# A change to a kernel

A Trainium2 kernel in raw Bass. Each change is traced through the code before it is run; then its result is given, and at the end why.

## The inputs

From the reference program:

~~~python
D_MODEL = 1024
BATCH = 1
SEQ = 256
DEPTH = 1
D_MIX = 2 * D_MODEL
EPS = 1e-6
NEG_INF = -1e30
ATT_WIDTH = D_MIX // 4
ATT_HEAD_DIM = 64
ATT_HEADS = ATT_WIDTH // ATT_HEAD_DIM
MOBA_BLOCK = 256
MOBA_TOPK = 3
MOBA_Q_CHUNK = 32
SSM_WIDTH = D_MIX // 2
SSM_HEAD_DIM = 64
SSM_HEADS = SSM_WIDTH // SSM_HEAD_DIM
SSM_GROUPS = 2
SSM_STATE = 128
SSM_CONV = 4
SSM_CHUNK = 128
SSM_CONV_DIM = SSM_WIDTH + 2 * SSM_GROUPS * SSM_STATE
MLSTM_WIDTH = D_MIX // 4
MLSTM_HEAD_DIM = 128
MLSTM_HEADS = MLSTM_WIDTH // MLSTM_HEAD_DIM
MLSTM_CONV = 4
MLSTM_CHUNK = 128
FFN_HIDDEN = 11 * D_MODEL // 4
FFN_CONV = 3
PROJ_SIZES = (ATT_WIDTH, ATT_WIDTH, ATT_WIDTH,
              SSM_WIDTH, SSM_CONV_DIM, SSM_HEADS,
              2 * MLSTM_WIDTH, MLSTM_WIDTH, MLSTM_WIDTH,
              MLSTM_HEADS, MLSTM_HEADS)
P_IN = sum(PROJ_SIZES)
kernel_name = "hybrid_moba_ssd_mlstm_convglu"
~~~

The reference program's inputs, by name, type and shape:

~~~text
x: float32 [1, 256, 1024]
norm1_w: float32 [1, 1024]
w_in: float32 [1, 1024, 6168]
q_norm_w: float32 [1, 64]
k_norm_w: float32 [1, 64]
ssm_conv_w: float32 [1, 4, 1536]
ssm_conv_b: float32 [1, 1536]
ssm_dt_bias: float32 [1, 16]
ssm_a_log: float32 [1, 16]
ssm_d: float32 [1, 16]
ssm_norm_w: float32 [1, 1024]
mlstm_conv_w: float32 [1, 4, 1024]
mlstm_conv_b: float32 [1, 1024]
mlstm_i_bias: float32 [1, 4]
mlstm_f_bias: float32 [1, 4]
mlstm_norm_w: float32 [1, 512]
w_out: float32 [1, 2048, 1024]
norm2_w: float32 [1, 1024]
ffn_w_up: float32 [1, 1024, 5632]
ffn_conv_w: float32 [1, 3, 2816]
ffn_conv_b: float32 [1, 2816]
ffn_w_down: float32 [1, 2816, 1024]
~~~

## The kernel

This version passes the check below. Parts that the changes do not touch are left out, as marked.

~~~python
from contextlib import ExitStack
import concourse.bass as bass
from concourse import mybir
F32 = mybir.dt.float32
F32R = mybir.dt.float32r
ACT = mybir.ActivationFunctionType
ALU = mybir.AluOpType
AX = mybir.AxisListType
P = 128
EPS = 1e-6
NEG = -1e30
def columns(D, SH):
    AW, SW = D // 2, D
    MW = D // 2
# ... lines 15 to 21 left out
    GC = 512
    groups = [o_xbc, o_xbc + GC, o_xbc + 2 * GC, o_mqk, o_mqk + GC, o_mv, 0, AW, o_mo, 2 * AW, o_z, o_z + GC]
    return groups, o_dt, o_if
OUT_PAIRS = [0, 12, 14, 2, 4, 6, 8, 10]
def build(nc, A, out):
    _, T, D = A["x"].shape
    NT = T // P
    KD = D // P
    AW, DH = D // 2, 64
    AH = AW // DH
    SW = D
    SH, NG = SW // 64, 2
    MW = D // 2
    MH = MW // P
# ... lines 36 to 38 left out
    GC = 512
    SCALE_A = DH ** -0.5
    SCALE_M = float(P) ** -0.5
    VA = 132
    assert (T, D, SH, AH, MH) == (256, 1024, 16, 8, 4) and FC % 2 == 0 and FJ % 2 == 1
# ... lines 44 to 52 left out
    with ExitStack() as ctx:
        def sb(name, shape, dt=F32):
            return ctx.enter_context(nc.sbuf_tensor(name, shape, dt))
        def sem(name):
            return ctx.enter_context(nc.semaphore(name))
        x_pad = sb("x_pad", [P, NT, D + 1])
        x_sb = x_pad[:, :, 0:D]
        w_b = sb("w_b", [P, KD + NR * 2048])
        wraw = w_b[:, KD:].rearrange("p (r n) -> p r n", r=NR)
        n1 = w_b[:, 0:KD]
        whi = sb("whi", [P, NR, 2048], F32R)
        wlo = sb("wlo", [P, NR, 2048], F32R)
        hT = sb("hT", [P, KD, 2, T], F32R)
        hT_hi, hT_lo = hT[:, :, 0, :], hT[:, :, 1, :]
        mixT_hi = sb("mixT_hi", [P, 8, T], F32R)
        mixT_lo = sb("mixT_lo", [P, 8, T], F32R)
        xn = sb("xn", [P, NT, D])
        yT = xn[:, :, :].rearrange("p a n -> p (a n)").rearrange("p (c t) -> p c t", c=KD)
        stat = sb("stat", [P, 40])
        par = sb("par", [P, P + 4 * FC + 2 + 4 + KD])
        ident = sb("ident", [P, P])
        cmask = sb("cmask", [P, 384])
        ones = sb("ones", [P, P])
        gr = sb("gr", [P, 2, T])
        rbc = sb("rbc", [P, T])
        rdiag = sb("rdiag", [P, NT, P])
        expa = sb("expa", [16, 1])
        ld = sb("ld", [16, T])
        mrow = sb("mrow", [4, T])
        mstart = sb("mstart", [4, 1])
        cols = sb("cols", [P, 6 * 16 + 5 * 4])
        sums = sb("sums", [P, AH, 8])
        sums2 = sb("sums2", [P, 2, NT * AH])
        vaug = sb("vaug", [P, NT, MH, VA])
        mqkT = sb("mqkT", [P, 8, T])
        acc = sb("acc", [P, 2, 2, T])
        junk = acc[:, :, :, :].rearrange("p a b t -> p (a b t)")
        xbcT = sb("xbcT", [P, 12, T])
        qkT = xbcT
        v_att = xbcT[:, 8:12, :].rearrange("p c t -> p (c t)").rearrange("p (c n) -> p c n", c=NT)
        so_b = sb("so_b", [P, 1024])
        so = so_b[:, :].rearrange("p (c n) -> p c n", c=NT)
        rows_low = so_b[:, 0:T]
        seg_b = sb("seg_b", [P, 2048])
        seg = seg_b[:, :].rearrange("p (a h c l) -> p a c h l", a=2, c=NT, h=4)
        w24 = seg_b[:, 2 * P:2 * P + KD * 64].rearrange("p (q n) -> p q n", n=32)
        xdt_b = sb("xdt_b", [P, 2048])
        xdt = xdt_b[:, :].rearrange("p (c n) -> p c n", c=NT)
        pT = xdt_b[:, 0:4 * 384].rearrange("p (a n) -> p a n", a=4)
        r_u, r_e, r_v, r_l = (xdt_b[0:16, i * 512:(i + 1) * 512].rearrange("r (a t) -> r a t", a=2) for i in range(4))
        turned_b = xdt_b[:, 0:384]
        sz_b = sb("sz_b", [P, 2048])
        szT = sz_b[:, :].rearrange("p (c t) -> p c t", c=KD)
        qk_rows = sz_b[:, :].rearrange("p (i n) -> p i n", i=2)
# ... lines 107 to 116 stand in the diff
        w24_both = w24_b.rearrange("p (k n) -> p k n", k=KD)
# ... lines 118 to 124 stand in the diff
        cb_b = sb("cb_b", [P, 512])
        cbT = cb_b[:, :].rearrange("p (g c l) -> p g c l", g=NG, c=NT)
# ... lines 127 to 133 stand in the diff
        mx = [ctx.enter_context(nc.psum_tensor(f"mx{i}", [P, 1024], F32)) for i in range(2)]
        bank = [mx[0][:, 0:512], mx[0][:, 512:1024], mx[1][:, 0:512], mx[1][:, 512:1024]]
        def turned_home(c):
            return bank[c][:, 0:T] if c < 4 else pj[1][:, (c - 4) * T:(c - 3) * T]
        four_low, four = (m[:, :].rearrange("p (b x) -> p b x", b=2)[:, :, 0:2 * VA]
                          .rearrange("p b (h e) -> p b h e", e=VA)[:, :, :, 0:P + 1] for m in mx)
        def home2(c):
            return bank[c % 4][:, c // 4 * T:(c // 4 + 1) * T]
        y_home = (bank[2], bank[1], bank[2], bank[3])
        def four_of(ap):
            return ap.rearrange("p (b h) e -> p b h e", b=2)[:, :, :, 0:P + 1]
        C_DT, C_LD, C_DTE = (0, 16), (32, 48), 80
        C_G, C_ENM, C_WI = (96, 100), (104, 108), 112
        _, p_n2, p_scw, p_scb, p_mcw, p_mcb, p_mn, p_sn = 0, 8, 16, 64, 76, 108, 116, 120
        p_fcw, p_fcb, p_qn = P, P + 3 * FC, P + 4 * FC
        p_b3 = p_qn + 2
        p_D = p_b3 + 4
        bias3 = par[:, p_b3:p_b3 + 4]
        names = """x_in0 x_in1 par_in w24_in consts wdma0 wdma1 wdma2 hi_done lo_done lo_pool unit_done
# ... lines 153 to 161 stand in the diff
            x2_ps x2_ready ssq2 ms2 rt2 r2_ready rdiag_ready rbc_ps rbc_ready h2_ps h2_hi h2_lo gscaled
            low_copied summed gbase gtap gconv gact gprod ghi glo tail_added last_ps res_ready out_done""".split()
        s = type("Signals", (), {name: sem(name) for name in names})
        wdma = [s.wdma0, s.wdma1, s.wdma2]
        w0_in = [s.w0_in0, s.w0_in1, s.w0_in2, s.w0_in2]
        ld_rows = nc.dram_tensor("ld_rows", [1, SH * T], F32)
        m_rows_d = nc.dram_tensor("m_rows_d", [1, MH * T], F32)
        block = ctx.enter_context(nc.Block())
        def in_unit(u):
            return A["w_in"][(u - 1) * P:u * P, :]
        def out_unit(i):
# ... lines 173 to 197 left out
        def conv_home(u):
            return {3: mx[1], 4: mx[0], 5: pj[0], 7: mx[1], 9: pj[0]}.get(u, pj[1])
# ... lines 200 to 206 left out
        def tail_home(k):
            t, at, n = TAIL[k]
            return mx[t][:, at:at + n] if k < 3 else pj[k - 3][:, 0:n]
# ... lines 210 to 229 left out
        def _(sp):
            def slot_free(u):
                if not isinstance(u, int) or u >= NR:
                    lo_ready(sp, u - NR)
            def keep_rows():
                sp.wait_ge(s.rows_mx, 1)
                sp.dma_start(ld_rows.ap().rearrange("o (r t) -> (o r) t", t=T), ld[:, :]).then_inc(s.rows_kept, 16)
                sp.dma_start(m_rows_d.ap().rearrange("o (r t) -> (o r) t", t=T), mrow[:, :]).then_inc(s.rows_kept, 16)
            def spread_m():
                sp.wait_ge(s.rows_kept, 32)
                sp.dma_start(Wm_b[:, 0:1024], m_rows_d.ap().to_broadcast([P, MH * T])).then_inc(s.mb_spread, 16)
            def spread_ld(j):
                if j >= 2:
                    sp.wait_ge(s.y_ps, j - 1)
# ... lines 244 to 250 stand in the diff
            rows_jobs = {8: [(keep_rows, ())], 9: [(spread_m, ())], 10: [(spread_ld, (0,)), (spread_ld, (1,))],
                         15: [(spread_el, ())], 18: [(spread_ld, (2,))], 20: [(spread_ld, (3,))]}
            sp.dma_start(x_sb[:, 0, :], A["x"][0, 0:P, :]).then_inc(s.x_in0, 16)
            sp.dma_start(x_sb[:, 1, :], A["x"][0, P:T, :]).then_inc(s.x_in1, 16)
            sp.dma_start(w_b[:, 0:KD + 512], A["w0a"][:, :]).then_inc(s.w0_in0, 16)
            sp.dma_start(w_b[:, KD + 512:KD + 1024], A["w0b"][:, :]).then_inc(s.w0_in1, 16)
            sp.dma_start(w_b[:, KD + 1024:KD + 2048], A["w0c"][:, :]).then_inc(s.w0_in2, 16)
            sp.dma_start(w24, A["w24"].rearrange("p (q n) -> p q n", n=32)).then_inc(s.w24_in, 16)
            for u in range(1, U_OUT):
                slot_free(u)
                sp.dma_start(wraw[:, u % NR, :], in_unit(u)).then_inc(wdma[u % NR], 16)
                if u == 1:
                    sp.dma_start(par[:, :], A["par"][:, :]).then_inc(s.par_in, 16)
                for job, args in rows_jobs.get(u, []):
                    job(*args)
            for i in range(len(OUT_PAIRS)):
                slot_free(U_OUT + i)
                sp.dma_start(wraw[:, (U_OUT + i) % NR, :], out_unit(i)).then_inc(wdma[(U_OUT + i) % NR], 16)
            def load_up(u, slot, j, half):
                slot_free(u)
                sp.dma_start(wraw[:, slot, :], up_unit(j, half)).then_inc(wdma[slot], 16)
            def load_down(u, slot, j):
                slot_free(u)
                sp.dma_start(wraw[:, slot, :], down_unit(j)).then_inc(wdma[slot], 16)
# ... lines 275 to 279 left out
            with sp.Fori(0, FJ - 2) as m:
# ... lines 281 to 284 left out
            sp.wait_ge(s.res_ready, 2)
            sp.dma_start(out[0, 0:P, :], x_sb[:, 0, :]).then_inc(s.out_done, 16)
            for k in (2, 3, 4):
                t, at, n = TAIL[k]
                sp.wait_ge(s.res_ready, k + 1)
                sp.dma_start(out[0, P:T, at:at + n], x_sb[:, t, at:at + n]).then_inc(s.out_done, 16)
            sp.wait_ge(s.out_done, 16 * 4)
        NCONST = 10
        @block.gpsimd
        def _(pool):
# ... lines 295 to 304 left out
            const(pool.memset(vaug[:, :, :, P:VA], 1.0))
# ... lines 306 to 329 left out
            pool.wait_ge(s.w_exp, MH * NT)
            wv = Wm_b[:, 0:1024].rearrange("p (a t) -> p a t", t=P)
            pool.affine_select(out=wv, in_=wv, compare_op=ALU.is_ge, fill=0.0, base=0,
                               pattern=[[0, MH * NT], [1, P]], channel_multiplier=-1).then_inc(s.w_sel, 1)
# ... lines 334 to 345 left out
        def _(act):
            def split(u, slot=None, count=None):
# ... lines 348 to 352 left out
                nc.scalar.copy(whi[:, slot, :], wraw[:, slot, :]).then_inc(s.hi_done, 1)
# ... lines 354 to 375 left out
            def conv_low(u):
                act.wait_ge(s.unit_done, u + 1)
                if u >= 4:
                    act.wait_ge(s.conv_sum, u - 3)
                nc.scalar.copy(conv_half(u), part_of(conv_home(u), 1)).then_inc(s.conv_low, 1)
            def conv_base(g, b):
                if g:
                    act.wait_ge(s.conv_sum, 2 * g + b - 1)
# ... lines 384 to 390 left out
            def conv_act(g, b):
                act.wait_ge(s.conv_done, 2 * g + b + 1)
                c = (g - 3 if g >= 3 else g) * 4 + 2 * b
                nc.scalar.activation((mqkT if g >= 3 else xbcT)[:, c:c + 2, :], acc[:, b, :, :], ACT.Silu).then_inc(s.conv_act, 1)
            def rows_copy():
                act.wait_ge(s.small_ps, 1)
                nc.scalar.copy(rows_low[0:16, :], bank[0][32:48, 0:T]).then_inc(s.rows_copied, 1)
                nc.scalar.copy(rows_low[64:80, :], bank[0][96:112, 0:T]).then_inc(s.rows_copied, 1)
# ... lines 399 to 405 left out
            def rows_softplus():
                act.wait_ge(s.par_in, 16)
                act.wait_ge(s.rows_abs, 1)
                nc.scalar.activation(r_e, r_e, ACT.Exp, scale=-1.0).then_inc(s.rows_e, 1)
                nc.scalar.activation(expa[:, :], bias3[0:16, 3:4], ACT.Exp).then_inc(s.expa_r, 1)
                act.wait_ge(s.rows_v, 1)
                nc.scalar.activation(r_l, r_v, ACT.Ln).then_inc(s.rows_l, 1)
            def rows_exps():
                act.wait_ge(s.rows_mx, 1)
                nc.scalar.activation(r_dec[:, 0:P], ld[:, 0:P], ACT.Exp, bias=ld[:, P - 1:P], scale=-1.0).then_inc(s.rows_ex, 1)
                for c, row in enumerate((32, 64)):
                    nc.scalar.activation(turned_b[row:row + 4, 2 * P:3 * P], r_enm[:, c * P:(c + 1) * P], ACT.Exp,
                                         scale=-1.0).then_inc(s.rows_ex, 1)
                nc.scalar.activation(turned_b[64:68, P:T], mrow[:, P:T], ACT.Exp, bias=mstart[:, 0:1], scale=-1.0).then_inc(s.rows_ex, 1)
                nc.scalar.copy(turned_b[32:48, 0:T], ld[:, :]).then_inc(s.rows_ex, 1)
                nc.scalar.copy(turned_b[96:100, 0:T], r_g).then_inc(s.rows_ex, 1)
            def w_exp():
                act.wait_ge(s.mb_spread, 16)
                act.wait_ge(s.cols_ready, 6)
                for h in range(MH):
                    for c in range(NT):
                        nc.scalar.activation(Wm[:, h, c, :], Wm[:, h, c, :], ACT.Exp, scale=-1.0,
                                             bias=cols[:, C_G[c] + h:C_G[c] + h + 1]).then_inc(s.w_exp, 1)
# ... lines 429 to 441 stand in the diff
                    for h in range(4):
                        nc.scalar.activation(seg[:, j % 2, c, h, :], seg[:, j % 2, c, h, :], ACT.Exp,
                                             bias=cols[:, C_LD[c] + 4 * j + h:C_LD[c] + 4 * j + h + 1]).then_inc(s.seg_exp, 1)
            def mv_copy():
# ... lines 446 to 454 stand in the diff
            def qk_square(g):
                group_computed(g)
                nc.scalar.activation(qk_rows[:, g - G_AQ, :], pj[g % 2][:, :], ACT.Square).then_inc(s.qk_sq, 1)
            def qk_root(i):
                act.wait_ge(s.qk_ms, i + 1)
                r = sums2[:, i, :]
                nc.scalar.activation(r, r, ACT.Sqrt).then_inc(s.qk_rt, 1)
            def qk_evac(i):
                act.wait_ge(s.qkT_ps, i + 1)
                nc.scalar.activation(qkT[:, 4 * i:4 * i + 4, :], mx[0][:, :].rearrange("p (c t) -> p c t", c=4), ACT.Copy,
                                     scale=par[:, p_qn + i:p_qn + i + 1]).then_inc(s.qk_normed, 1)
            def av_copy():
                group_computed(G_AV)
                nc.scalar.copy(v_att, pj[G_AV % 2][:, :].rearrange("p (c n) -> p c n", c=NT)).then_inc(s.av_ready, 1)
# ... lines 469 to 473 left out
            def exp_table():
                nc.scalar.preload_act_table(ACT.Exp)
            def z_low(i):
                act.wait_ge(s.unit_done, U_Z + i + 1)
                nc.scalar.copy(szT[:, 2 * i:2 * i + 2, :], high(i % 2, 1)).then_inc(s.z_low, 1)
# ... lines 479 to 481 left out
            def p_exp(h):
                act.wait_ge(s.p_masked, h + 1)
                for t, (a, b) in enumerate(((0, P), (P, 384))):
                    nc.scalar.activation(pr[h][:, a:b], pr[h][:, a:b], ACT.Exp, scale=SCALE_A,
                                         bias=sums[:, h, 2 + t:3 + t], accum_out=sums[:, h, 4 + t:5 + t]).then_inc(s.p_exp, 1)
            def pT_copy(h):
# ... lines 488 to 490 left out
                nc.scalar.copy(pT[:, h % 4, :], turned_p(h)).then_inc(s.pT_copied, 1)
            def att_hi(r):
                act.wait_ge(s.o_ps, 2 * r + 2)
                nc.scalar.copy(mixT_hi[:, r, :], out_home(r)).then_inc(s.att_hi, 1)
            def m_norm(c):
                act.wait_ge(s.h_ready, c + 1)
                nc.scalar.activation(junk[:, c * 512:(c + 1) * 512].rearrange("p (h d) -> p h d", h=MH),
                                     nu[:, c, :, 0:P], ACT.Square).then_inc(s.mnorm_sq, 1)
# ... lines 499 to 510 left out
            def at(slot, job, *args):
                jobs.setdefault(slot, []).append((job, args))
            def first_at(slot, job, *args):
                first_jobs.setdefault(slot, []).append((job, args))
# ... lines 515 to 520 left out
            first_at(3, conv_low, 2)
            at(3, rows_exps)
            at(3, silu_table)
            first_at(4, conv_low, 3)
# ... lines 525 to 528 left out
            first_at(5, conv_low, 4)
# ... lines 530 to 532 left out
            first_at(6, conv_low, 5)
            at(6, conv_base, 2, 1)
            at(6, conv_act, 2, 0)
            first_at(7, conv_low, 6)
            first_at(7, conv_act, 2, 1)
            first_at(7, conv_base, 3, 0)
            first_at(8, conv_low, 7)
            first_at(8, conv_base, 3, 1)
            at(8, conv_act, 3, 0)
            first_at(9, conv_low, 8)
            first_at(9, conv_base, 4, 0)
            at(9, conv_act, 3, 1)
            first_at(10, conv_low, 9)
            at(10, conv_base, 4, 1)
            at(10, conv_act, 4, 0)
# ... lines 548 to 557 stand in the diff
            for j in range(4):
                at((11, 12, 16, 17)[j], seg_exp, j)
            at(14, qk_square, G_AQ)
            at(15, qk_root, 0)
            at(16, qk_square, G_AK)
            at(18, qk_evac, 1)
            at(18, mo_evac)
            at(19, m_norm, 0)
            at(20, av_copy)
            for h in (0, 1):
                at(19, p_exp, h)
            for h in (2, 3):
                at(20, p_exp, h)
            first_at(21, pT_copy, 0)
            first_at(21, pT_copy, 1)
            at(21, z_low, 0)
            at(21, m_norm, 1)
            first_at(22, z_low, 1)
# ... lines 576 to 590 left out
            first_at(26, att_hi, 2)
            first_at(26, att_hi, 3)
            for h in range(4, AH):
                at(24, pT_copy, h)
            for g in range(NG):
# ... lines 596 to 598 left out
            def piece_hi(u, k):
# ... lines 600 to 603 left out
                cs = slice(k * 512, (k + 1) * 512)
                nc.scalar.copy(whi[:, u, cs], wraw[:, u, cs]).then_inc((s.w0_hi, s.w1_hi)[u], 1)
            def h_hi(c):
                act.wait_ge(s.hT_ps, c + 1 if c < 4 else KD)
# ... lines 608 to 632 left out
            nc.scalar.copy(w24hi, w24).then_inc(s.w24_hi, 1)
            for c in range(4, KD):
# ... lines 635 to 643 left out
            def x2_square(half, t):
                act.wait_ge(s.x2_ready, 2 * half + t + 1)
                cs = slice(half * 512, (half + 1) * 512)
                nc.scalar.activation(xn[:, t, cs], x_sb[:, t, cs], ACT.Square,
                                     accum_out=stat[:, 32 + 2 * half + t:33 + 2 * half + t]).then_inc(s.ssq2, 1)
            def x2_hi(half):
                for c in range(4 * half, 4 * half + 4):
                    act.wait_ge(s.h2_ps, c + 1)
                    if c == KD - 1:
# ... lines 653 to 663 left out
            def low_copy(i, h):
                act.wait_ge(s.unit_done, up_count(i, h))
                nc.scalar.copy(low[:, h, :, :], high(h, 1)).then_inc(s.low_copied, 1)
# ... lines 667 to 672 left out
            def last_gate(i, b):
                for k in range(2):
# ... lines 675 to 685 left out
                    nc.scalar.copy(gT_hi[:, b, k, :], glu[:, k, :]).then_inc(s.ghi, 1)
# ... lines 687 to 691 left out
            def gate_hi(i, b):
                act.wait_ge(s.gprod, i + 1)
                nc.scalar.copy(gT_hi[:, b, :, :], glu).then_inc(s.ghi, 1)
# ... lines 695 to 713 left out
        def _(dve):
# ... lines 715 to 769 left out
            def rows_scans():
                dve.wait_ge(s.expa_r, 1)
                link(nc.vector.tensor_scalar(r_dta, r_u[:, 0, :], expa[:, 0:1], -1.0, ALU.mult, ALU.mult))
                for c in range(NT):
                    q = slice(c * P, (c + 1) * P)
# ... lines 775 to 794 left out
            def conv_sum(u):
                dve.wait_ge(s.conv_low, u - 1)
                hi = part_of(conv_home(u), 0)
                nc.vector.tensor_tensor(hi, hi, conv_half(u), ALU.add).then_inc(s.conv_sum, 1)
# ... lines 799 to 813 left out
            def xs_evac(c, half):
                dve.wait_ge(s.cols_ready, 6)
                dve.wait_ge(s.xs_ps, 2 * c + half + 1)
                ps = bank[half].rearrange("p (h d) -> p h d", h=8)
                cs = slice(half * GC, (half + 1) * GC)
                def of(ap):
                    return ap.rearrange("p (h d) -> p h d", h=8)
                if c == 0:
                    nc.vector.tensor_tensor(of(xw_b[:, cs]), ps, heads(cols[:, C_DTE + 8 * half:C_DTE + 8 * half + 8], 64), ALU.mult)
                d = C_DT[c] + 8 * half
                nc.vector.tensor_tensor(of(xdt[:, c, cs]), ps, heads(cols[:, d:d + 8], 64), ALU.mult).then_inc(s.xs_done, 1)
            def skip(g):
                dve.wait_ge(s.conv_act, 2 * g + 2)
                for c in range(4 * g, 4 * g + 4):
                    mark(nc.vector.tensor_scalar(yT[:, c, :], xbcT[:, c, :], par[:, p_D + c:p_D + c + 1], None, ALU.mult))
            def inter_evac():
                dve.wait_ge(s.inter_ps, 1)
                dve.wait_ge(s.el_ready, 1)
                for g in range(NG):
                    el = EL[:, 4 * g:4 * g + 4, :]
                    nc.vector.tensor_tensor(el, bank[2 + g].rearrange("p (c l) -> p c l", c=4), el, ALU.mult).then_inc(s.inter_read, 1)
                dve.wait_ge(s.inter_read, NG)
                settled()
                nc.vector.tensor_tensor(yT[:, :, P:T], yT[:, :, P:T], EL, ALU.add).then_inc(s.inter_done, 1)
            def mt(j):
                dve.wait_ge(s.seg_masked, j + 1)
                dve.wait_ge(s.bc_copied, 2)
                for c in range(NT):
                    cb = cbT[:, j // 2, c, :].unsqueeze(1).to_broadcast([P, 4, P])
                    nc.vector.tensor_tensor(seg[:, j % 2, c, :, :], seg[:, j % 2, c, :, :], cb, ALU.mult).then_inc(s.mt_ready, 1)
            def y_add(j):
                dve.wait_ge(s.y_ps, j + 1)
                if j == 0:
# ... lines 847 to 859 stand in the diff
                                               scalar=SCALE_M, in1=Wm[:, :, c, :], op0=ALU.mult, op1=ALU.mult).then_inc(s.sw_ready, 1)
# ... lines 861 to 867 stand in the diff
                nv = four_of(nu[:, 1, :, :])
                nc.vector.tensor_tensor(nv, nv, four, ALU.add).then_inc(s.nu_part, 1)
            def m_rows(c):
                dve.wait_ge(s.nu_part, c + 1)
                den = stat[:, 24 + 4 * c:28 + 4 * c]
                raw = nu[:, c, :, P:P + 1].rearrange("p h o -> p (h o)")
                link(nc.vector.scalar_tensor_tensor(out=den, in0=raw, scalar=-1.0, in1=raw, op0=ALU.mult, op1=ALU.max))
                link(nc.vector.tensor_tensor(den, den, cols[:, C_ENM[c]:C_ENM[c] + 4], ALU.max))
                link(nc.vector.reciprocal(den, den))
                nv = nu[:, c, :, 0:P]
                nc.vector.tensor_tensor(nv, nv, heads(den, P), ALU.mult).then_inc(s.h_ready, 1)
            def m_ssq(c):
                dve.wait_ge(s.mnorm_sq, c + 1)
                st = stat[:, 8 + 4 * c:12 + 4 * c]
                link(nc.vector.tensor_reduce(st, junk[:, c * 512:(c + 1) * 512].rearrange("p (h d) -> p h d", h=MH), AX.X, ALU.add))
                nc.vector.tensor_scalar(st, st, 1.0 / P, EPS, ALU.mult, ALU.add).then_inc(s.mnorm_ssq, 1)
            def m_gate(c):
# ... lines 885 to 888 left out
                nv = nu[:, c, :, 0:P]
                link(nc.vector.tensor_tensor(nv, nv, heads(st, P), ALU.mult))
                nc.vector.tensor_tensor(nv, nv, so[:, c, :].rearrange("p (h d) -> p h d", h=MH), ALU.mult).then_inc(s.ml_rows, 1)
# ... lines 892 to 943 left out
            def y_ms():
                dve.wait_ge(s.yg_ssq, 1)
                nc.vector.tensor_scalar(stat[:, 20:24], bank[0][:, 0:4], 1.0 / GC, EPS, ALU.mult, ALU.add).then_inc(s.yg_ms, 1)
# ... lines 947 to 953 left out
            def add_ssm():
                dve.wait_ge(s.unit_done, U_OUT + 6)
                dve.wait_ge(s.yg_r, 1)
                for t in range(NT):
                    dve.wait_ge(s.x2_att, t + 1)
                    nc.vector.scalar_tensor_tensor(out=x_sb[:, t, :], in0=mx[t][:, :], scalar=stat[:, 20 + 2 * t:21 + 2 * t],
                                                   in1=x_sb[:, t, :], op0=ALU.mult, op1=ALU.add).then_inc(s.x2_g0, 1)
            jobs, first_jobs = {}, {}
            def at(slot, job, *args):
                jobs.setdefault(slot, []).append((job, args))
            def first_at(slot, job, *args):
                first_jobs.setdefault(slot, []).append((job, args))
            at(0, rows_softplus)
            first_at(2, rows_scans)
            first_at(3, conv_sum, 2)
            at(3, conv_taps, 0, 0)
            at(3, conv_taps, 0, 1)
            first_at(4, conv_sum, 3)
            at(4, conv_taps, 1, 0)
            first_at(5, conv_sum, 4)
            at(5, conv_taps, 1, 1)
            at(5, conv_taps, 2, 0)
            first_at(6, conv_sum, 5)
            at(6, conv_taps, 2, 1)
            first_at(7, conv_sum, 6)
            at(7, cols_copy)
            at(7, conv_taps, 3, 0)
            first_at(8, conv_sum, 7)
            at(8, xs_evac, 0, 0)
            at(8, xs_evac, 0, 1)
            at(8, conv_taps, 3, 1)
            first_at(9, conv_sum, 8)
            first_at(9, xs_evac, 1, 0)
            first_at(9, xs_evac, 1, 1)
            first_at(9, conv_taps, 4, 0)
            first_at(10, conv_sum, 9)
            at(10, conv_taps, 4, 1)
            at(11, skip, 0)
            at(11, skip, 1)
            at(12, inter_evac)
            for j in range(4):
                if j == 2:
                    at(16, sw_evac, 1)
                if j == 1:
                    first_at(13, mt, 1)
                else:
                    at((12, None, 16, 18)[j], mt, j)
                if j < 2:
# ... lines 1002 to 1008 stand in the diff
                at(15 + 2 * i, qk_scale, i)
# ... lines 1010 to 1016 stand in the diff
                    at(19 + r, job, 2 * r + 1)
            first_at(21, m_rows, 1)
            at(21, z_sum, 0)
            at(21, m_gate, 0)
            at(21, m_ssq, 1)
            first_at(22, p_mask, 4)
            first_at(22, p_mask, 5)
            first_at(22, z_sum, 1)
            at(22, m_gate, 1)
            at(22, z_sum, 2)
# ... lines 1027 to 1033 left out
            first_at(26, att_lo, 2)
            first_at(26, att_lo, 3)
# ... lines 1036 to 1038 left out
            for g in range(NG):
# ... lines 1040 to 1047 left out
            def piece_lo(u, k):
                cs = slice(k * 512, (k + 1) * 512)
# ... lines 1050 to 1059 left out
            right = slice(D // 2, D)
# ... lines 1061 to 1080 left out
            for c in range(4, KD):
# ... lines 1082 to 1091 left out
            def add_mix(half, t):
# ... lines 1093 to 1096 left out
                cs = slice(half * 512, (half + 1) * 512)
# ... lines 1098 to 1198 left out
            nc.vector.scalar_tensor_tensor(out=x_sb[:, 1, 512:1024], in0=mx[1][:, 512:1024], scalar=stat[:, 39:40], in1=x_sb[:, 1, 512:1024],
# ... lines 1200 to 1206 left out
        def _(pe):
# ... lines 1208 to 1212 left out
            def channels_first(ps, slot, half, turned=None, pieces=None, between=None):
                for k in range(4):
# ... lines 1215 to 1221 left out
                    for c in range(4):
                        w = slice(k * 512 + c * P, k * 512 + (c + 1) * P)
                        ins = products(ps[:, c * T:(c + 1) * T], whi[:, slot, w], wlo[:, slot, w], hT_hi[:, kk, :], hT_lo[:, kk, :],
                                       kk == 0 and c % 2 == 0, kk == KD - 1, shared=True)
                return ins
            def tokens_first(ps, slot, half):
                for k in range(4):
                    kk = half * 4 + k
                    w = slice(k * 512, (k + 1) * 512)
                    for t in range(NT):
                        q = slice(t * P, (t + 1) * P)
                        ins = products(ps[:, t * 512:(t + 1) * 512], hT_hi[:, kk, q], hT_lo[:, kk, q],
                                       whi[:, slot, w], wlo[:, slot, w], kk == 0, kk == KD - 1)
                return ins
            def pairs(home, slot, ks, turned=None, narrow_first=False):
                for k in ks:
                    if turned:
                        pe.wait_ge(turned, k + 1)
                    for j in range(2):
                        w = slice(k * 256 + j * P, k * 256 + (j + 1) * P)
# ... lines 1242 to 1245 left out
                        ins = nc.tensor.matmul(ps[:, 0:T], wlo[:, slot, w], hT[:, k, 0, :], start=early, stop=k == KD - 1, skip_group_check=True)
# ... lines 1247 to 1249 left out
            def rows_times_pair(dst, a_hi, a_lo, slot, first, last, ready=None, z_read=False, ffn=False):
                for k in range(2):
                    if ready:
                        ready(k)
                    for t in range(NT):
                        if z_read and k == 0:
                            pe.wait_ge(s.z_sum, NT + t + 1)
                        q = slice(t * P, (t + 1) * P)
                        for half in range(2):
                            w = slice(k * 1024 + half * 512, k * 1024 + (half + 1) * 512)
# ... lines 1260 to 1262 left out
            def transpose(dst, src, k=P):
                return nc.tensor.transpose(dst, src, ident[0:k, 0:k])
            def mm(dst, a, b, start=True, stop=True):
                return nc.tensor.matmul(dst, a, b, start=start, stop=stop)
            def turn_rows(rows_sem, ps_sem):
                for t in range(NT):
                    pe.wait_ge(rows_sem, t + 1)
                    for c in range(KD):
# ... lines 1271 to 1273 left out
            def turn_scaled(t, c):
                return mm(turned_home(c)[:, t * P:(t + 1) * P], x_sb[:, t, c * P:(c + 1) * P], rdiag[:, t, :])
# ... lines 1276 to 1282 left out
            def turn_right(t):
                for c in range(4, KD):
# ... lines 1285 to 1311 left out
            def small_proj():
                pe.wait_ge(s.w24_lo, 1)
                for k in range(KD):
                    pe.wait_ge(s.lo_T, k + 1)
                    mm(bank[0][:, 0:T], w24_both[:, k, :], hT_hi[:, k, :], k == 0, False)
                    ins = mm(bank[0][:, 0:T], w24_both[:, k, :], hT_lo[:, k, :], False, k == KD - 1)
# ... lines 1318 to 1325 left out
            def xs_turn(c):
# ... lines 1327 to 1329 left out
                else:
                    pe.wait_ge(s.xs_done, 2)
                for half in range(2):
                    for i in range(4):
                        ins = transpose(bank[half][:, i * P:(i + 1) * P], xbcT[:, 4 * half + i, c * P:(c + 1) * P])
                    ins.then_inc(s.xs_ps, 1)
            def bc():
                pe.wait_ge(s.conv_act, 6)
                pe.wait_ge(s.xs_done, 4)
                for g in range(NG):
                    for c in range(NT):
                        q = slice(c * P, (c + 1) * P)
                        k = 2 * g + c
# ... lines 1343 to 1361 stand in the diff
                if j == 0:
                    pe.wait_ge(s.inter_read, NG)
                elif j == 1:
                    pe.wait_ge(s.bc_copied, 2)
                else:
                    pe.wait_ge(s.nu_part, 2)
                for c in range(NT):
                    for h in range(4):
                        hh = 4 * j + h
                        rows = slice(64 * (h % 2), 64 * (h % 2) + 64)
# ... lines 1372 to 1383 stand in the diff
                    pe.wait_ge(s.conv_act, 10)
                else:
                    pe.wait_ge(s.sw_ready, 1)
                q = slice(c * P, (c + 1) * P)
                for h in range(MH):
                    ins = mm(bank[3][:, h * P:(h + 1) * P], mqkT[:, 4 + h, q], mqkT[:, h, q])
                ins.then_inc(s.sc_ps, 1)
            def four_mm(lhs, rhs, signal, home=1):
# ... lines 1392 to 1416 stand in the diff
                                        qk_rows[:, i, t * 512 + c * P:t * 512 + (c + 1) * P])
                ins.then_inc(s.qkT_ps, 1)
            def s_out(h):
                pe.wait_ge(s.qk_normed, 2)
                if h < 2:
                    pe.wait_ge(s.mo_ready, 1)
                elif h in (4, 5):
                    pe.wait_ge(s.p_masked, h - 1)
                elif h >= 6:
                    pe.wait_ge(s.pT_copied, h - 5)
                hp = slice(64 * (h % 2), 64 * (h % 2) + 64)
                q, k = qkT[hp, h // 2, :], qkT[hp, 4 + h // 2, :]
                mm(score_home(h)[:, 0:P], q[:, 0:P], k[:, 0:P])
                mm(score_home(h)[:, P:384], q[:, P:T], k).then_inc(s.s_ps, 1)
# ... lines 1431 to 1443 left out
            def o_out(h):
# ... lines 1445 to 1451 left out
                mm(o[:, 0:T], v_att[:, 0, 64 * h:64 * h + 64], pT[:, h % 4, 0:T], True, False)
                mm(o[:, P:T], v_att[:, 1, 64 * h:64 * h + 64], pT[:, h % 4, T:384], False, True).then_inc(s.o_ps, 1)
            def ml_turn():
                pe.wait_ge(s.ml_rows, NT)
                pe.wait_ge(s.pT_copied, 4)
                for b in range(2):
                    for i in range(2):
                        for c in range(NT):
                            ins = transpose(bank[b][:, i * T + c * P:i * T + (c + 1) * P], nu[:, c, 2 * b + i, 0:P])
                    ins.then_inc(s.mlT_ps, 1)
            def y_ssq():
                pe.wait_ge(s.yg_sum, NG)
                pe.wait_ge(s.mlT_lo, MH)
                for t in range(NT):
                    for g in range(NG):
                        ins = mm(bank[0][:, 2 * t + g:2 * t + g + 1], szT[:, 4 * g, t * P:(t + 1) * P], ones[:, 0:1])
                ins.then_inc(s.yg_ssq, 1)
            jobs = {}
            def at(slot, job, *args):
                jobs.setdefault(slot, []).append((job, args))
            at(0, small_proj)
            at(6, cols_turn)
# ... lines 1474 to 1492 stand in the diff
                at(18, s_out, h)
            for h in range(4):
                at(20 + h // 2 * 2, pT_out, h)
                at(21, s_out, h + 4)
                at(23, o_out, h)
                at(24, pT_out, h + 4)
            for h in range(4, AH):
                at(25, o_out, h)
            at(23, ml_turn)
            at(26, y_ssq)
            pe.wait_ge(s.consts, 1)
            for _ in range(12):
                mm(bank[3][:, 0:P], ones[:, :], ones[:, :])
# ... lines 1506 to 1510 left out
            for u in range(U_OUT):
# ... lines 1512 to 1527 left out
                elif u < 2 * NCONV:
                    pairs(conv_home(u), u % NR, range(KD), narrow_first=u == 2).then_inc(s.unit_done, 1)
                elif u >= U_Z:
                    pairs(pj[u % 2], u % NR, range(KD), narrow_first=u == U_Z + NT).then_inc(s.unit_done, 1)
# ... lines 1532 to 1547 left out
            for i, kc in enumerate(OUT_PAIRS[:-1]):
# ... lines 1549 to 1556 left out
                rows_times_pair(mx if 4 <= i < 6 else pj, [a for a, _ in parts], [b for _, b in parts], u % NR, i in (0, 4, 6), i in (3, 5),
# ... lines 1558 to 1560 left out
            def last_pair(half, t):
                kc, u = OUT_PAIRS[-1], U_FFN - 1
                for k in range(2):
                    a_hi, a_lo = mix(kc + k)
                    w = slice(k * 1024 + half * 512, k * 1024 + (half + 1) * 512)
# ... lines 1566 to 1575 left out
            def spread_r():
                pe.wait_ge(s.rdiag_ready, NT)
                for t in range(NT):
                    ins = mm(bank[3][:, t * P:(t + 1) * P], ones[:, :], rdiag[:, t, :])
# ... lines 1580 to 1587 left out
            def down(i, b, slot, unit, first=False, last=False):
# ... lines 1589 to 1592 left out
                rows_times_pair(mx, [gT_hi[:, b, k, :] for k in range(2)], [gT_lo[:, b, k, :] for k in range(2)],
# ... lines 1594 to 1596 left out
            first, rest = range(KD // 2), range(KD // 2, KD)
# ... lines 1598 to 1604 left out
            def step(i, b, first=False, last=False):
                for h in range(2):
                    pe.wait_ge(s.summed, i * 2 + (h + 1))
                    lo_ready(pe, step_unit(i, h))
                    pairs(pj[h], step_slot(h), range(KD), narrow_first=h == 0 and not first).then_inc(s.unit_done, 1)
# ... lines 1610 to 1613 left out
            def tail(k, c):
                t, at, n = TAIL[k]
                q, w = slice(t * P, (t + 1) * P), slice(c * 1024 + at, c * 1024 + at + n)
# ... lines 1617 to 1628 left out
def laid_out(inputs):
    import numpy as np
    x = np.ascontiguousarray(inputs["x"])
    D = x.shape[2]
    KD = D // P
    SH = inputs["ssm_d"].shape[1]
# ... lines 1635 to 1643 left out
    w24 = np.zeros((P, KD, 64), np.float32)
    for c, n, o in ((0, SH, o_dt), (32, 4, o_if + 4), (36, 4, o_if)):
        w24[:, :, c:c + n] = w_in[:, o:o + n].reshape(KD, P, n).transpose(1, 0, 2)
    par = np.zeros((P, P + 4 * FC + 2 + 4 + KD), np.float32)
# ... lines 1648 to 1661 left out
    par[:, col:col + KD] = np.repeat(np.asarray(inputs["ssm_d"])[0], D // SH).reshape(KD, P).transpose(1, 0)
    in_pairs = (1, 2, 3, 4, 10, 11)
    w_rows = np.concatenate([rows for g, o in enumerate(groups)
                             for rows in ([rows_to_lines(w_in[:, c:c + 256], KD) for c in (o, o + 256)] if g in in_pairs
                                          else [rows_to_lines(w_in[:, o:o + 512], 4)])])
    return {
        "x": x,
        "w0a": np.concatenate([np.asarray(inputs["norm1_w"]).reshape(KD, P).transpose(1, 0), w_rows[0:P, 0:512]], axis=1),
# ... lines 1670 to 1672 left out
        "w24": w24.reshape(P, KD * 64),
        "par": par,
        "w_out": np.concatenate([rows_to_lines(w_out[kc * P:(kc + 2) * P, :], 2) for kc in OUT_PAIRS]),
        "w_up": np.concatenate([rows_to_lines(w, KD) for w in up]),
        "w_down": rows_to_lines(w_down, 2),
    }
def kernel(**inputs):
# ... lines 1680 to 1685 left out
    for name, laid in laid_out(inputs).items():
        a = _np.ascontiguousarray(laid)
        arrays[f"in_{name}"] = a
        args[name] = nc.dram_tensor(f"in_{name}", a.shape, _mybir.dt.from_np(a.dtype), kind="ExternalInput").ap()
# ... lines 1690 to 1694 left out
~~~

## The check

Each version is built for the chip and then run in the instruction-level simulator with its race detector on. The run must end, and the outputs must be finite and agree with the reference within bounds. A version can fail by a data race, a semaphore race, a deadlock, NaN or inf, wrong values, a read of memory that it has not written, or a refusal by the build. The simulator fills memory that was never written with NaN and refuses most reads of bytes that still belong to an earlier tile.

## Change 1, to the kernel above

~~~diff
--- before.py
+++ after.py
@@ -107,10 +107,8 @@
         r_nli, r_cumf, r_g, r_enm = (sz_b[0:4, i * T:(i + 1) * T] for i in range(4))
         r_dec = sz_b[0:16, 5 * T:6 * T]
         r_dta = sz_b[0:16, 6 * T:7 * T]
-        xw_b = sb("xw_b", [P, 1056])
-        ktok = xw_b[:, 0:512].rearrange("p (h e) -> p h e", h=MH)
-        Cst = xw_b[:, 512:512 + MH * VA].rearrange("p (h e) -> p h e", h=MH)
-        EL = xw_b[:, 0:1024].rearrange("p (c l) -> p c l", c=KD)
+        xw_b = sb("xw_b", [P, 1024])
+        sx = xw_b[:, 0:512].rearrange("p (h t) -> p h t", h=MH)
         Wm_b = sb("Wm_b", [P, NT * MH * VA])
         Wm = Wm_b[:, 0:1024].rearrange("p (h c t) -> p h c t", h=MH, c=NT)
         w24_b = mixT_hi[:, :, :].rearrange("p c t -> p (c t)")[:, 0:KD * P]
@@ -118,7 +116,7 @@
         w24hi, w24lo = (w24_b.rearrange("p (q h n) -> p q h n", h=2, n=32)[:, :, h, :] for h in range(2))
         nu = Wm_b[:, :].rearrange("p (c h e) -> p c h e", c=NT, h=MH)
         st_b = sb("st_b", [P, 1024])
-        Sst = st_b[:, :].rearrange("p (g n) -> p g n", g=NG)
+        EL = st_b[:, :].rearrange("p (c l) -> p c l", c=KD)
         sw = st_b[:, :].rearrange("p (c h t) -> p c h t", c=NT, h=MH)
         low = st_b[:, :].rearrange("p (h j t) -> p h j t", h=2, j=2)
         gv = mqkT[:, 0:4, :].rearrange("p (h j) t -> p h j t", h=2)
@@ -127,7 +125,7 @@
         glu = cb_b[:, :].rearrange("p (i t) -> p i t", i=2)
         pr = [cb_b[:, 0:384], xw_b[:, 0:384], sz_b[:, 1024:1408], sz_b[:, 1536:1920], seg_b[:, 0:384],
               cb_b[:, 0:384], xw_b[:, 0:384], seg_b[:, 384:768]]
-        btok = sb("btok", [P, NG, P])
+        cb_past = sb("cb_past", [P, NG, P])
         gT_hi = mixT_hi[:, 0:4, :].rearrange("p (a i) t -> p a i t", a=2)
         gT_lo = mixT_lo[:, 0:4, :].rearrange("p (a i) t -> p a i t", a=2)
         pj = [ctx.enter_context(nc.psum_tensor(f"pj{i}", [P, 1024], F32)) for i in range(2)]
@@ -153,9 +151,9 @@
             w0_in0 w0_in1 w0_in2 w0_first w0_hi w0_lo w1_hi w1_lo ssq0_left ssq0_right ssq1_left ssq1_right root_inv diag0 diag1 rt1 xn_first xn_second hT_ps hi_T lo_T w24_hi w24_lo small_ps rows_copied rows_gates gates_in
             rows_abs rows_e rows_v rows_l expa_r rows_mx rows_kept mb_spread ldb_even ldb_odd rows_ex rows_sc cols_ps cols_ready
             w_exp w_sel vec conv_base conv_done conv_act mv_ready mo_ready av_ready z_low z_sum z_ready
-            conv_low conv_sum xs_ps xs_done bc_ps bc_copied st_ps st_copied el_spread el_ready inter_ps inter_read inter_done
+            conv_low conv_sum xs_ps xs_done bc_ps bc_copied el_spread el_ready inter_ps inter_read inter_done
             seg_exp seg_masked mt_ready y_ps y_added
-            kt_ps ktok_ready sc_ps sw_ready cst_ps cst_copied num0_ps nu_part int1_ps int1_done num1_ps
+            sx_ps sx_ready sc_ps sw_ready num0_ps nu_part int1_ps int1_done num1_ps
             h_ready mnorm_sq mnorm_ssq mnorm_rt ml_rows mlT_ps mlT_hi mlT_lo
             qk_sq qk_ms qk_rt qk_rows qkT_ps qk_normed s_ps p_masked p_exp p_scaled pT_ps pT_copied o_ps att_hi att_lo
             yg_ready yg_sq yg_sum yg_ssq yg_ms yg_rt yg_r ssmT_hi ssmT_lo x2_att x2_g0
@@ -244,7 +242,6 @@
                 sp.dma_start(seg_b[:, (j % 2) * 1024:(j % 2 + 1) * 1024],
                              ld_rows.ap()[:, j * 1024:(j + 1) * 1024].to_broadcast([P, 4 * T])).then_inc((s.ldb_even, s.ldb_odd)[j % 2], 16)
             def spread_el():
-                sp.wait_ge(s.st_ps, 1)
                 for a in range(2):
                     rows = ld_rows.ap().rearrange("o (c a t) -> o c a t", a=2, t=T)[:, :, a, P:T]
                     sp.dma_start(EL[64 * a:64 * a + 64, :, :], rows.to_broadcast([64, KD, P])).then_inc(s.el_spread, 16)
@@ -429,13 +426,10 @@
             def bc_copy():
                 act.wait_ge(s.bc_ps, 2)
                 nc.scalar.copy(cb_b[:, :], bank[0]).then_inc(s.bc_copied, 1)
-                nc.scalar.copy(btok[:, :, :].rearrange("p g n -> p (g n)"), bank[1][:, 0:NG * P]).then_inc(s.bc_copied, 1)
-            def st_copy():
-                act.wait_ge(s.st_ps, 1)
-                nc.scalar.copy(st_b[:, :], mx[1][:, :]).then_inc(s.st_copied, 1)
+                nc.scalar.copy(cb_past[:, :, :].rearrange("p g l -> p (g l)"), bank[1][:, 0:NG * P]).then_inc(s.bc_copied, 1)
             def el_exp():
                 act.wait_ge(s.el_spread, 32)
-                nc.scalar.activation(xw_b[:, 0:1024], xw_b[:, 0:1024], ACT.Exp).then_inc(s.el_ready, 1)
+                nc.scalar.activation(EL, EL, ACT.Exp).then_inc(s.el_ready, 1)
             def seg_exp(j):
                 act.wait_ge((s.ldb_even, s.ldb_odd)[j % 2], 16 * (j // 2 + 1))
                 for c in range(NT):
@@ -446,9 +440,6 @@
                 group_computed(G_MV)
                 nc.scalar.copy(vaug[:, :, :, 0:P],
                                pj[G_MV % 2][:, :].rearrange("p (c h d) -> p c h d", c=NT, h=MH)).then_inc(s.mv_ready, 1)
-            def cst_copy():
-                act.wait_ge(s.cst_ps, 1)
-                nc.scalar.copy(four_of(Cst), four_low).then_inc(s.cst_copied, 1)
             def nu0_copy():
                 act.wait_ge(s.num0_ps, 1)
                 nc.scalar.copy(four_of(nu[:, 0, :, :]), four).then_inc(s.nu_part, 1)
@@ -548,10 +539,8 @@
             at(11, conv_act, 4, 1)
             at(7, w_exp)
             at(10, bc_copy)
-            at(11, st_copy)
             at(12, el_exp)
             at(12, mv_copy)
-            at(16, cst_copy)
             at(17, qk_root, 1)
             at(17, nu0_copy)
             at(17, qk_evac, 0)
@@ -847,13 +836,13 @@
                     dve.wait_ge(s.inter_done, 1)
                 yv = yT[:, 2 * j:2 * j + 2, :]
                 nc.vector.tensor_tensor(yv, yv, y_home[j].rearrange("p (c t) -> p c t", c=2), ALU.add).then_inc(s.y_added, 1)
-            def ktok_evac():
-                dve.wait_ge(s.kt_ps, 1)
+            def sx_evac():
+                dve.wait_ge(s.sx_ps, 1)
                 dve.wait_ge(s.inter_done, 1)
                 dve.wait_ge(s.w_sel, 1)
                 w = Wm[:, :, 0, P - 1:P].to_broadcast([P, MH, P])
-                nc.vector.scalar_tensor_tensor(out=ktok, in0=bank[0].rearrange("p (h e) -> p h e", h=MH), scalar=SCALE_M,
-                                               in1=w, op0=ALU.mult, op1=ALU.mult).then_inc(s.ktok_ready, 1)
+                nc.vector.scalar_tensor_tensor(out=sx, in0=bank[0].rearrange("p (h t) -> p h t", h=MH), scalar=SCALE_M,
+                                               in1=w, op0=ALU.mult, op1=ALU.mult).then_inc(s.sx_ready, 1)
             def sw_evac(c):
                 dve.wait_ge(s.sc_ps, c + 1)
                 nc.vector.scalar_tensor_tensor(out=sw[:, c, :, :], in0=bank[3].rearrange("p (h t) -> p h t", h=MH),
@@ -861,7 +850,7 @@
             def int1_evac():
                 dve.wait_ge(s.int1_ps, 1)
                 wi = cols[:, C_WI:C_WI + 4].rearrange("p (b h) -> p b h", b=2).unsqueeze(3).to_broadcast([P, 2, 2, P + 1])
-                nc.vector.tensor_tensor(four_of(nu[:, 1, :, :]), four, wi, ALU.mult).then_inc(s.int1_done, 1)
+                nc.vector.tensor_tensor(four_of(nu[:, 1, :, :]), four_low, wi, ALU.mult).then_inc(s.int1_done, 1)
             def nu1_evac():
                 dve.wait_ge(s.num1_ps, 1)
                 dve.wait_ge(s.int1_done, 1)
@@ -1002,7 +991,7 @@
                     at(14, y_add, j)
                 else:
                     first_at(20, y_add, j)
-            at(14, ktok_evac)
+            at(14, sx_evac)
             at(14, sw_evac, 0)
             for i in range(2):
                 at(14 + 2 * i, qk_ssq, i)
@@ -1010,7 +999,7 @@
             at(18, m_rows, 0)
             at(18, nu1_evac)
             at(19, m_ssq, 0)
-            first_at(18, int1_evac)
+            first_at(16, int1_evac)
             for r in range(2):
                 for job in (p_mask, p_scale):
                     at(19 + r, job, 2 * r)
@@ -1343,19 +1332,15 @@
                         ins = mm(bank[0][:, k * P:(k + 1) * P], xbcT[:, 8 + g, q], xbcT[:, 10 + g, q])
                 ins.then_inc(s.bc_ps, 1)
                 for g in range(NG):
-                    ins = transpose(bank[1][:, g * P:(g + 1) * P], xbcT[:, 8 + g, 0:P])
+                    ins = mm(bank[1][:, g * P:(g + 1) * P], xbcT[:, 8 + g, 0:P], xbcT[:, 10 + g, P:T])
                 ins.then_inc(s.bc_ps, 1)
-            def state():
+            def inter():
                 pe.wait_ge(s.bc_copied, 2)
                 pe.wait_ge(s.conv_done, 8)
-                mm(bank[2], btok[:, 0, :], xw_b[:, 0:GC])
-                mm(bank[3][:, 0:3 * P], btok[:, 1, :], xw_b[:, GC:GC + 3 * P])
-                mm(bank[3][:, 3 * P:GC], btok[:, 1, :], xw_b[:, GC + 3 * P:2 * GC]).then_inc(s.st_ps, 1)
-            def inter():
-                pe.wait_ge(s.st_copied, 1)
                 for g in range(NG):
                     for i in range(4):
-                        ins = mm(bank[2 + g][:, i * P:(i + 1) * P], Sst[:, g, i * P:(i + 1) * P], xbcT[:, 10 + g, P:T])
+                        q = slice(g * GC + i * P, g * GC + (i + 1) * P)
+                        ins = mm(bank[2 + g][:, i * P:(i + 1) * P], xw_b[:, q], cb_past[:, g, :])
                 ins.then_inc(s.inter_ps, 1)
             def y_out(j):
                 pe.wait_ge(s.mt_ready, NT * (j + 1))
@@ -1372,12 +1357,12 @@
                         ins = mm(y_home[j][rows, h // 2 * T + c * P:h // 2 * T + (c + 1) * P], xdt[:, c, hh * 64:(hh + 1) * 64],
                                  seg[:, j % 2, c, h, :])
                 ins.then_inc(s.y_ps, 1)
-            def kt():
+            def scores_past():
                 pe.wait_ge(s.conv_act, 10)
                 pe.wait_ge(s.bc_copied, 2)
                 for h in range(MH):
-                    ins = transpose(bank[0][:, h * P:(h + 1) * P], mqkT[:, 4 + h, 0:P])
-                ins.then_inc(s.kt_ps, 1)
+                    ins = mm(bank[0][:, h * P:(h + 1) * P], mqkT[:, 4 + h, 0:P], mqkT[:, h, P:T])
+                ins.then_inc(s.sx_ps, 1)
             def scores(c):
                 if c == 0:
                     pe.wait_ge(s.inter_read, NG)
@@ -1392,25 +1377,21 @@
                 for h in range(MH):
                     ins = mm(mx[home][:, (h // 2) * 512 + (h % 2) * VA:(h // 2) * 512 + (h % 2) * VA + P + 1], lhs(h), rhs(h))
                 ins.then_inc(signal, 1)
-            def cst():
+            def int1():
                 pe.wait_ge(s.mv_ready, 1)
-                pe.wait_ge(s.ktok_ready, 1)
+                pe.wait_ge(s.sx_ready, 1)
                 pe.wait_ge(s.y_added, 2)
-                four_mm(lambda h: ktok[:, h, :], lambda h: vaug[:, 0, h, 0:P + 1], s.cst_ps, 0)
+                four_mm(lambda h: sx[:, h, :], lambda h: vaug[:, 0, h, 0:P + 1], s.int1_ps, 0)
             def num0():
                 pe.wait_ge(s.sw_ready, 2)
                 pe.wait_ge(s.y_added, 2)
                 four_mm(lambda h: sw[:, 0, h, :], lambda h: vaug[:, 0, h, 0:P + 1], s.num0_ps)
-            def int1():
+            def num1():
                 pe.wait_ge(s.nu_part, 1)
-                pe.wait_ge(s.cst_copied, 1)
-                four_mm(lambda h: mqkT[:, h, P:T], lambda h: Cst[:, h, 0:P + 1], s.int1_ps)
-            def num1():
-                pe.wait_ge(s.int1_done, 1)
                 four_mm(lambda h: sw[:, 1, h, :], lambda h: vaug[:, 1, h, 0:P + 1], s.num1_ps)
             def qk_turn(i):
                 pe.wait_ge(s.qk_rows, i + 1)
-                pe.wait_ge(*((s.cst_copied, 1), (s.qk_normed, 1))[i])
+                pe.wait_ge(*((s.int1_done, 1), (s.qk_normed, 1))[i])
                 for c in range(4):
                     for t in range(NT):
                         ins = transpose(mx[0][:, c * T + t * P:c * T + (t + 1) * P],
@@ -1474,19 +1455,17 @@
             at(7, xs_turn, 0)
             at(8, xs_turn, 1)
             at(9, bc)
-            at(10, state)
-            at(11, inter)
+            at(10, inter)
             at(13, y_out, 0)
             at(13, y_out, 1)
-            at(13, kt)
+            at(13, scores_past)
             at(13, scores, 0)
-            at(15, cst)
+            at(15, int1)
             at(15, scores, 1)
             at(16, num0)
             at(16, qk_turn, 0)
             at(17, qk_turn, 1)
-            at(17, int1)
-            at(18, num1)
+            at(17, num1)
             at(19, y_out, 2)
             at(19, y_out, 3)
             for h in range(4):
~~~

### Trace

**Step 1. Hunks in order.**
- Buffers: `xw_b` goes from 1056 to 1024 columns. `ktok` and `Cst` go, and `sx` takes `xw_b[:, 0:512]`. `EL` moves from `xw_b` to `st_b`, and `Sst` goes. `btok` becomes `cb_past`, same shape.
- Names: `st_ps`, `st_copied`, `kt_ps`, `ktok_ready`, `cst_ps` and `cst_copied` go. `sx_ps` and `sx_ready` come.
- SP: `spread_el` loses its wait on `st_ps`.
- ACT: `st_copy` and `cst_copy` go. `bc_copy` fills `cb_past`. `el_exp` works on `EL` in `st_b`.
- DVE: `ktok_evac` becomes `sx_evac`. `int1_evac` reads `four_low` (mx[0]) and moves from `first_at(18)` to `first_at(16)`.
- PE: `bc` multiplies into bank 1. `state` goes and `inter` moves to slot 10. `kt` becomes `scores_past`. `cst` becomes `int1` at slot 15 in mx[0]. `num1` moves to slot 17. `qk_turn(0)` waits for `int1_done`.

**Step 2. Is the SSM algebra preserved?** `bc` gives bank 1 block g = `xbcT[8+g, past].T @ xbcT[10+g, future]`, which is [past, future], 128×128. `inter` computes `xw_b[:, q].T @ cb_past[:, g, :]`, which is [channel, future]. For g=0, i=0, q is 0:128; for g=1, i=3, q is 896:1024. Block i of bank 2+g is channel chunk 4g+i, as `EL[:, 4*g:4*g+4, :]` expects. The two products are only regrouped.

**Step 3. Banks and waits of `inter`.** It writes banks 2 and 3, where conv unit 7 had `mx[1]`. `conv_done >= 8` covers units 0 to 7. `bc_copied >= 2` covers `cb_past`, and `bc` itself waited for `xs_done >= 4`, so `xw_b` is complete. ACT's `bc_copy` stands in slot 10, and its input comes from PE slot 9, so no cycle appears. Each block is one start/stop product, so a second start clearing bits in the bank harms nothing.

**Step 4. Is `EL` safe in `st_b` without the `st_ps` wait?** That wait protected `xw_b`, which `EL` no longer overlays. The DMA source was secured by the `rows_kept >= 32` wait in `spread_m`, earlier on SP. `el_exp` waits for the full 32, and `inter_evac` waits for `el_ready`. The next visible writer of `st_b` is `sw_evac(0)`; `sx_evac`, ahead of it on DVE, waits for `inter_done`. The definition of `conv_half` is left out; no printed line puts it in `st_b`.

**Step 5. `sx` and bank 0.** `scores_past` waits for `bc_copied >= 2`, so ACT has left bank 0. It produces [past s, future t] per head. `sx_evac` multiplies by `SCALE_M` and `Wm[:, :, 0, 127]`, broadcast over t. It writes `xw_b[:, 0:512]` after `inter_done`, which follows `inter_ps`, so PE has finished reading `xw_b`. One PSUM input is legal for DVE. `pr[1]` comes into use only behind `s_out`, which PE issues at slot 18 after `int1` at slot 15.

**Step 6. `int1` algebra and home.** `sx[:, h, :].T @ vaug[:, 0, h, 0:129]` is [t, e], and the row weight `wi` follows in `int1_evac`: the same result as q times the weighted k-v state. It writes mx[0]; `sx_ready` frees bank 0 and `y_added >= 2` frees bank 1. `qk_turn(0)` takes mx[0] after `int1_done`. `num0` writes mx[1], and `num1` waits for `nu_part >= 1`, ACT's copy out of it. Every removed semaphore has lost its waits too.

**Step 7. What does the earlier `int1_evac` overwrite?** It writes `four_of(nu[:, 1, :, :])`. `nu` overlays all of `Wm_b` as (c h e), with 4·132 = 528 columns per c. The writes for c=1 are:
- h=0: 528:657
- h=1: 660:789
- h=2: 792:921
- h=3: 924:1053

`Wm` is `Wm_b[:, 0:1024]` as (h c t). `sw_evac(1)` reads `Wm[:, :, 1, :]`:
- h=0: 128:256
- h=1: 384:512
- h=2: 640:768
- h=3: 896:1024

Columns 640:657, 660:768, 896:921 and 924:1024 are in both sets.

**Step 8. Which of the two comes first on DVE?** `at(16, sw_evac, 1)` is in the ordinary jobs of slot 16, and `int1_evac` is now `first_at(16)`. The driving loop is left out, but two separate lists named `first_jobs` and `jobs` leave the first list ahead within a slot. Before the change `int1_evac` stood in slot 18, behind the last read of `Wm`. Now the write comes ahead of the read.

Could a wait reverse this? `int1_evac` waits for `int1_ps`, which PE raises at slot 15 without needing `sw_ready >= 2`. Nothing holds it back until `sw_evac(1)` has read.

**Step 9. Is the read at least ordered after the write?** `sw_evac(1)` waits only for `sc_ps >= 2`. `scores(1)` on PE waits for `sw_ready >= 1`, given by `sw_evac(0)` at DVE slot 14, so that chain does not pass through `int1_done`. The waits on `int1_done` are in `nu1_evac` and `qk_turn(0)`, both later. The Trainium skill's VectorE page says the DRAIN does not make a same-engine read-after-write safe, and that such a pair needs a semaphore. The kernel follows this elsewhere: `nu1_evac` waits for DVE's own `int1_done`, and `inter_evac` for its own `inter_read`. Here DVE writes columns 640:657 and then reads them with no visible wait on the writer. The slot's weight-splitting lines are left out, but no printed line there waits on `int1_done`.

**Step 10. The values, apart from the race.** Even with the write landed, `sw[:, 1, 2, :]` and `sw[:, 1, 3, :]` would take weighted numerator values in place of the mLSTM decay weights. `num1` then gives wrong rows for chunk 1, heads 2 and 3. The data is finite, so NaN is not the expected form.

**Step 11. Remaining places.** `nu0_copy` writes `nu[:, 0]` after `num0_ps`, and `num0` waits for `sw_ready >= 2`, so that overlay is still guarded. `mt(2)` touches `seg_b`, not `Wm_b`. The new waits close no cycle: `int1` needs DVE slot 14 and ACT slot 12, and DVE slot 16 needs PE slot 15.

**Step 12. Weighing.** The moved `int1_evac` destroys live `Wm` columns before `sw_evac(1)` reads them. Two consequences follow: an unordered DVE write and read of the same SBUF bytes, met while the simulation runs, and wrong outputs, met only at the comparison. The race should be reported first. Wrong values are the second candidate, should a hidden wait order the pair.

Verdict before the run: it fails with a data race (chance of passing: 4 in 100).

### Result

The version failed with a data race.

~~~text
RaceCondition: Single-core race (core 0)
READ(Wm_b) without proper synchronization with prior op WRITE(Wm_b) which is DVE instruction #153, but this READ is only synchronized with DVE instructions through #151.
Prior Instruction I-1168 : DVE TensorTensor wait:S[int1_ps]>=1 out=[dt.float32@Wm_b_set+528:[[1056, 128], [132, 4], [1, 129]]] in=[dt.float32@mx0_set:[[1024, 128], [512, 2], [132, 2], [1, 129]], dt.float32@cols_set+112:[[116, 128], [1, 4], [0, 129]]] op=AluOpType.mult  update:S[int1_done]++1
Current Instruction I-1172 : DVE TensorScalarPtr wait:S[sc_ps]>=2 out=[dt.float32@st_b_set+512:[[1024, 128], [1, 512]]] in=[dt.float32@mx1_set+512:[[1024, 128], [1, 512]], 0.08838834764831845, dt.float32@Wm_b_set+128:[[1056, 128], [256, 4], [1, 128]]] op0=AluOpType.mult reverse0=False op1=AluOpType.mult reverse1=False apply_transpose=False is_tensor_scalar_addr=False is_scalar_tensor_tensor=True is_tensor_tensor_scan=False negate_second_output=False  update:S[sw_ready]++1
~~~

## Trying a fix

Steps 7 to 9 found this: I-1168 is `int1_evac`, DVE #153, writing `Wm_b` from 528. I-1172 is `sw_evac(1)`, reading from 128 in steps of 256, synchronized only through #151. The repair must finish that read before `int1_evac` writes, yet keep the early slot 16.

~~~diff
--- before.py
+++ after.py
@@ -850,4 +850,5 @@
             def int1_evac():
                 dve.wait_ge(s.int1_ps, 1)
+                dve.wait_ge(s.sw_ready, 2)
                 wi = cols[:, C_WI:C_WI + 4].rearrange("p (b h) -> p b h", b=2).unsqueeze(3).to_broadcast([P, 2, 2, P + 1])
                 nc.vector.tensor_tensor(four_of(nu[:, 1, :, :]), four_low, wi, ALU.mult).then_inc(s.int1_done, 1)
@@ -984,4 +985,5 @@
                 if j == 2:
                     at(16, sw_evac, 1)
+                    at(16, int1_evac)
                 if j == 1:
                     first_at(13, mt, 1)
@@ -1000,5 +1002,4 @@
             at(18, nu1_evac)
             at(19, m_ssq, 0)
-            first_at(16, int1_evac)
             for r in range(2):
                 for job in (p_mask, p_scale):
~~~

`sw_evac(1)` now reads intact decay weights, and `sw_ready >= 2` orders the overwrite after it. The new wait could deadlock only if `sw_evac(1)` stood later; it stands directly ahead. On PE, `num0` already needs that count before `qk_turn(0)` waits for `int1_done`, so no cycle appears. `num1` and `nu1_evac` keep their waits. The remaining risk is a fault in left-out code after slot 16, which the early stop hid. Chance of passing: 91 in 100.

The patched version passed the check.

The run confirms that no race or wrong value remains in the check; the patched version was not run on a chip. The patch cures the fault. It gives up the place in `first_jobs` of slot 16, ahead of `sw_evac(1)`, and keeps the rest of the change. The new queue place and the wait on `sw_ready` were not tested apart, so the run does not prove that both are needed. No printed line shows another place to mend.

## Why change 1 failed

The deciding rule, from the race report and the Trainium skill's VectorE page, is that on VectorE a read after a write of the same bytes needs a wait or an explicit drain, even though one engine issues both. In the kernel before the change, the last read of `Wm` stood at slot 16 and `int1_evac` at `first_at(18)`. PE also issued `int1` after `num0`, which waits for `sw_ready >= 2`.

A chip would be harmed: landed writes replace decay weights before their use (not run).

The trace in hindsight. The first forecast, a data race, was right, and so was the forecast of the fix. Steps 7 to 9 decided it and hold: the column overlap, the reversed order within slot 16, and the missing wait.

Step 8 rested on the left-out driving loop running `first_jobs` first; the instruction order in the message settles it. Step 9's doubt about left-out slot lines is settled by "only synchronized with DVE instructions through #151". Steps 4 and 6 rested partly on unseen lines, such as `conv_half`; the patched version keeps those parts of the change, and no fault showed there. The wrong values of step 10 were never reached in the failing run. A wait on `int1_done` alone would have ordered only a read of destroyed data.

To carry over. When an evacuation is moved earlier and its output is a view over another buffer, work out both views' columns and find the last reader of the old contents. Check that this reader is issued first, and that a wait or an explicit drain orders the overwrite after it. Where a read follows a write of the same bytes, check also that a semaphore wait orders the pair, even on one VectorE queue.
